# A change to a kernel

A Trainium2 kernel in raw Bass. Each change is traced through the code before it is run; then its result is given, and at the end why.

## The inputs

From the reference program:

~~~python
D_MODEL = 1024
BATCH = 1
SEQ = 256
DEPTH = 2
RMS_EPS = 1e-6
Q_BLOCK = 128
MLA_HEADS = 4
MLA_NOPE = 64
MLA_ROPE = 32
MLA_V = 64
MLA_Q_LORA = 256
MLA_KV_LORA = 128
MLA_WIDTH = MLA_HEADS * MLA_V
ROPE_THETA = 10000.0
GDN_HEADS = 4
GDN_DK = 128
GDN_DV = 128
GDN_CONV = 4
GDN_CHUNK = 64
GDN_WIDTH = GDN_HEADS * GDN_DV
MOBA_HEADS = 4
MOBA_DH = 64
MOBA_BLOCK = 256
MOBA_TOPK = 3
MOBA_WIDTH = MOBA_HEADS * MOBA_DH
T5_BUCKETS = 32
T5_MAX_DIST = 2048
MIX_WIDTH = MLA_WIDTH + GDN_WIDTH + MOBA_WIDTH
IN_SIZES = (
    MLA_Q_LORA, MLA_KV_LORA, MLA_ROPE, MLA_WIDTH,
    GDN_HEADS * GDN_DK, GDN_HEADS * GDN_DK, GDN_WIDTH, GDN_WIDTH,
    GDN_HEADS, GDN_HEADS,
    MOBA_WIDTH, MOBA_WIDTH, MOBA_WIDTH, MOBA_WIDTH,
)
IN_COLS = sum(IN_SIZES)
DEPTH_2 = 4
N_MIXERS = 3
PLE_DIM = 256
D_FF = 2816
EPS = 1e-6
HG_HEADS = 8
HG_DK = D_MODEL // HG_HEADS
HG_DV = D_MODEL // HG_HEADS
HG_CHUNK = 64
ML_HEADS = 4
ML_DQK = D_MODEL // 2 // ML_HEADS
ML_DV = D_MODEL // ML_HEADS
def setup_inputs(seed=0):
    out = dict(first_inputs(seed))
    for name, value in second_inputs(seed + 1).items():
        if name != "x":
            out[name + "_2"] = value
    return out
def setup_inputs(seed=0):
    import zlib
    import numpy as np
    out = dict(_drawn_inputs(seed))
    spreads = {}
    factors = {'norm_w': 3.719,
     'mla_q_norm': 8.0,
     'mla_kv_norm': 8.0,
     'gdn_norm_w': 6.54,
     'hg_lower_bounds_2': 2.766,
     'hg_g_norm_2': 4.325,
     'ml_norm_2': 7.71,
     'sw_q_norm_2': 8.0,
     'sw_k_norm_2': 8.0,
     'sw_sinks_2': 178.112}
    for name, (base, spread) in spreads.items():
        noise = np.random.default_rng([zlib.crc32(name.encode()), seed]).standard_normal(out[name].shape)
        drawn = base * np.exp(spread * noise) if base else spread * noise
        out[name] = __import__('jax').numpy.asarray(drawn.astype(out[name].dtype))
    for name, factor in factors.items():
        out[name] = (out[name] * factor).astype(out[name].dtype)
    return out
~~~

## The kernel

This version passes the check below. Parts that the changes do not touch are left out, as marked.

~~~python
import numpy as np
from contextlib import ExitStack
import concourse.bass as bass
from concourse import mybir
F32 = mybir.dt.float32
F32R = mybir.dt.float32r
ALU = mybir.AluOpType
ACT = mybir.ActivationFunctionType
AX = mybir.AxisListType
P = 128
S = 256
TT = S // P
D = 1024
KD = D // P
# ... lines 15 to 30 left out
    def up(self):
        self.n += 1
        return self.sem, 1
# ... lines 34 to 36 left out
    def made(self, back=0):
        return self.sem, max(self.n - back, 0)
    def at(self, value):
        return self.sem, value
class Kernel:
# ... lines 42 to 44 left out
        self.used = 0
# ... lines 46 to 65 left out
    def lo(self, dve, c, i=0):
# ... lines 67 to 72 left out
    def hi_for(self, act, c):
        self.hi(act, c + AHEAD)
# ... lines 75 to 115 left out
        self.at, self.parts = 0, {}
# ... lines 117 to 122 left out
class Norm:
    def __init__(self, k, gain, squares=KD):
        self.k, self.gain = k, gain
# ... lines 126 to 131 left out
        self.b, self.hi, self.lo, self.free = b, k.xh[b], k.xl[b], k.read_until[b]
# ... lines 133 to 144 left out
    def square(self, act, m, at):
        act.wait_ge(*at)
        act.activation(self.k.xn[:, m, :], self.k.x[:, m, :], ACT.Square).then_inc(self.k("square_made").sem, 1)
    def fold(self, dve):
        k, xn = self.k, self.k.xn
        dve.wait_ge(*k("square_made").at(self.squares))
        dve.tensor_tensor(xn[:, 0:4, :], xn[:, 0:4, :], xn[:, 4:8, :], ALU.add).then_inc(*k("square_step").up())
        dve.wait_ge(*k("square_step").made())
        dve.tensor_tensor(xn[:, 0:2, :], xn[:, 0:2, :], xn[:, 2:4, :], ALU.add).then_inc(*k("square_step").up())
        dve.wait_ge(*k("square_step").made())
        dve.tensor_tensor(xn[:, 0, :], xn[:, 0, :], xn[:, 1, :], ALU.add).then_inc(*k("squares_folded").up())
    def fold_step(self, dve, n):
        fold_six(self.k, dve, n, self.k.xn, self.k("square_made").at(self.squares - KD + (4, 6, 6)[n]), "squares_folded")
    def made(self):
        self.k.take(self.b, self.h0, self.l0, 1)
        self.k.summed = self.tiles, self.k("square_made").at(self.squares)
# ... lines 161 to 172 left out
def norm(k, gain, ahead=False):
    block = k.block
    t = Norm(k, gain, squares=2)
    adds, at, late = k.adds, k.x_at, k.late
    xn, x = k.xn, k.x
# ... lines 178 to 180 left out
    def _(act):
        for m in range(KD):
            t.split_hi(act, m, at[m])
        for j in range(2):
            act.activation(half(xn, j), half(x, j), ACT.Square).then_inc(squares.sem, 1)
# ... lines 186 to 201 left out
class Inner:
    def __init__(self, k, gain, outer):
        self.k, self.gain = k, gain
# ... lines 205 to 207 left out
        def _(dve):
            dve.tensor_tensor(k.both_gains[:, :], gain, outer, ALU.mult).then_inc(*k("both_gains_ready").up())
# ... lines 210 to 292 left out
def ffn(k):
    block = k.block
# ... lines 295 to 315 left out
    def _(pe):
# ... lines 317 to 326 left out
        def first():
# ... lines 328 to 331 left out
            def high(j):
# ... lines 333 to 429 left out
    k.inner = None
# ... lines 431 to 439 left out
    before = xr.made()
# ... lines 441 to 465 left out
def ple(k, layer, next_gain):
    block = k.block
    c0 = k.used
    xr, pl = k("x_ready"), k("p_lo_ready")
    gate, prod = k("ple_gate_ready"), k("ple_gated")
# ... lines 471 to 483 left out
    after = [xr.at(x0 + m + 1) for m in range(KD)]
    @block.tensor
    def _(pe):
# ... lines 487 to 511 left out
        for m in range(2, KD):
            k.wait_chunk(pe, gc(m))
            pe.wait_ge(*(gate.at(g0 + m - 2) if m > 2 else k("misc_free").made()))
# ... lines 515 to 524 left out
    def _(act):
# ... lines 526 to 529 left out
        for m in range(KD):
# ... lines 531 to 533 left out
            act.activation(k.s[:, m % 2, :], out(m), ACT.Sigmoid).then_inc(*gate.up())
# ... lines 535 to 544 left out
    def _(dve):
# ... lines 546 to 549 left out
        for m in range(KD):
# ... lines 551 to 556 left out
            dve.wait_ge(*gate.at(g0 + m + 1))
# ... lines 558 to 577 left out
    def _(act):
        act.wait_ge(*k("logits_ready").made())
        act.dma_start(k.p_all[:, :, :, :], io["p"]).then_inc(*k("p_loaded").up_dma())
# ... lines 581 to 594 left out
    k.xn = k.sb("xn", [P, KD, S])
# ... lines 596 to 604 left out
    k.inner = None
# ... lines 606 to 625 left out
    k.ps_acc = ctx.enter_context(nc.psum_tensor("ps_acc", [P, 4, 2 * S], F32))
# ... lines 627 to 632 left out
    k.block = ctx.enter_context(nc.Block())
    return k
def start(k, io):
    block = k.block
# ... lines 637 to 659 left out
    def _(act):
        act.dma_start(k.vec[:, :], io["vec"]).then_inc(*k("gains_loaded").up_dma())
        x_half(act, 0)
# ... lines 663 to 670 left out
def first_norm(k, gain):
    block = k.block
    t = Norm(k, gain, squares=2)
    at, squares = k.x_at, k("square_made")
    @block.scalar
    def _(act):
# ... lines 677 to 684 left out
        for j in range(2):
            half = slice(4 * j, 4 * j + 4)
            act.activation(k.xn[:, half, :], k.x[:, half, :], ACT.Square).then_inc(squares.sem, 1)
# ... lines 688 to 700 left out
    def _(pe):
        pe.wait_ge(*k("ones_ready").made())
        for _ in range(WARM):
            pe.matmul(k.ps_misc[:, 0:P], k.ones[:, :], k.ones[:, :], start=True, stop=True)
    t.made()
CONSTS = {}
# ... lines 707 to 711 left out
    at = sum(p.shape[1] for p in _parts)
# ... lines 713 to 751 left out
def con(k, name, a=0, b=None):
    lo, hi = CONSTS[name]
# ... lines 754 to 756 left out
def project(k, tiles, kt=KD, first=False, scaled=True, with_rstd=False, side=False, again=False, beside=None, before=None, banks=None, later=False, hi_done=False, within=None, alone=0):
    block, made, up = tools(k)
# ... lines 759 to 770 left out
    s0 = sc.n
    order = [t for t in range(len(tiles)) if scaled and tiles[t][0] != "mul"]
    def reads(engine, eng, split):
        for t, (who, rows, width, work) in enumerate(tiles):
# ... lines 775 to 791 left out
            if engine == "dve" and who == "mul":
# ... lines 793 to 798 left out
                ins.then_inc(*up("product_read_dve"))
# ... lines 800 to 803 left out
            if who == engine:
                if scaled:
                    eng.wait_ge(*sc.at(s0 + order.index(t) + 1))
# ... lines 807 to 818 left out
        def _(dve):
            reads("dve", dve, k.lo_for)
        @block.scalar
        def _(act):
            reads("act", act, k.hi_for)
    else:
        @block.scalar
        def _(act):
            reads("act", act, k.hi_for)
        @block.vector
        def _(dve):
            reads("dve", dve, k.lo_for)
# ... lines 831 to 908 left out
    k.used += n
    if banks:
        return [read[t] for t in range(n)]
    for t in range(n):
        if first and t in (2, 3):
            k.acc_by.append(read[t])
# ... lines 915 to 921 left out
def project_rows(k, dst, cols, wide):
    block, made, up = tools(k)
    c0, per, N = k.used, CH // cols, min(cols, 2 * S)
# ... lines 925 to 928 left out
    def _(act):
        for c in range(n):
            k.hi_for(act, c0 + c)
# ... lines 932 to 948 left out
    def _(dve):
# ... lines 950 to 955 left out
        ins.then_inc(*up("product_read_dve"))
    if not wide:
        k.gu_taken(b, made("product_read_dve"))
        k.slot = 1 - b
    k.used += n
class OutProjection:
    def __init__(self, k, next_gain, inner=None):
        self.k, self.next_gain, self.inner = k, next_gain, inner
        self.at, self.begun, self.banks, self.left, self.c0 = {}, set(), None, [], None
    def split(self, pair):
        self.split_hi(pair)
        self.split_lo(pair)
    def split_hi(self, pair):
        k = self.k
        if not self.at:
            self.b = b = 1 - k.cur
            self.hi, self.lo, self.free = k.xh[b], k.xl[b], k.read_until[b]
        hi, tiles = self.hi, slice(2 * pair, 2 * pair + 2)
        y_at, first = k.y_at[pair], not self.at
        @k.block.scalar
        def _(act):
            if first and self.free:
                act.wait_ge(*k.chunk_done.at(self.free))
            act.wait_ge(*y_at)
            act.activation(hi[:, tiles, :], k.xn[:, tiles, :], ACT.Copy).then_inc(*k("xn_hi_ready").up())
        self.at[pair] = k("xn_hi_ready").made(), None
    def split_lo(self, pair):
        k, hi, lo = self.k, self.hi, self.lo
        tiles, hi_at = slice(2 * pair, 2 * pair + 2), self.at[pair][0]
        @k.block.vector
        def _(dve):
            dve.wait_ge(*hi_at)
            dve.tensor_tensor(lo[:, tiles, :], k.xn[:, tiles, :], hi[:, tiles, :], ALU.subtract)\
               .then_inc(*k("xn_lo_ready").up())
        self.at[pair] = hi_at, k("xn_lo_ready").made()
    def place(self, banks, left=()):
        self.banks, self.left, self.c0 = list(banks), list(left), self.k.used
# ... lines 993 to 1002 left out
    def units(self, pe, n):
        k = self.k
        now, self.left = self.left[:n], self.left[n:]
        for t, j in now:
# ... lines 1007 to 1009 left out
            k.products(pe, self.bank(t), (self.c0 + t) % NS, j * P, P, self.hi[:, j, :], self.lo[:, j, :], first, False)
    def finish(self, pairs):
        k, c0 = self.k, self.c0
        assert not self.left and k.used == c0
        k.read_until[k.cur] = c0
        k.cur, k.xn_hi, k.xn_lo = self.b, self.hi, self.lo
        pr = k("product_read_dve")
        x0 = pr.n
        at = [pr.at(x0 + m + 1) for m in range(KD)]
        pr.n += KD
        nxt, inner = Norm(k, self.next_gain), self.inner
        hi, lo = self.hi, self.lo
        @k.block.tensor
        def _(pe):
            for pair in pairs:
                pe.wait_ge(*self.at[pair][0])
                for j in (2 * pair, 2 * pair + 1):
                    for t in range(4):
                        k.with_hi(pe, self.bank(t), (c0 + t) % NS, j * P, P, hi[:, j, :], self.begin(pe, t))
                pe.wait_ge(*self.at[pair][1])
                for t in range(4):
                    for j in (2 * pair, 2 * pair + 1):
                        done = pair == pairs[-1] and j % 2 == 1
                        mm = k.with_lo(pe, self.bank(t), (c0 + t) % NS, j * P, P, lo[:, j, :], done)
                        if done:
                            mm.then_inc(k.chunk_done.sem, 1)
            for t in range(4, KD):
                k.wait_chunk(pe, c0 + t)
                pe.wait_ge(*at[t - 4])
                for j in range(KD):
                    mm = k.products(pe, self.bank(t), (c0 + t) % NS, j * P, P, hi[:, j, :], lo[:, j, :], j == 0, j == KD - 1)
                mm.then_inc(k.chunk_done.sem, 1)
        def x_parts(act, m):
            nxt.split_hi(act, m, at[m])
            nxt.square(act, m, at[m])
            if inner:
                inner.square(act, m)
        @k.block.scalar
        def _(act):
            for t in range(KD):
                if t < KD - 2:
                    k.hi_for(act, c0 + t)
                if t:
                    x_parts(act, t - 1)
                if t == KD - 2:
                    k.hi_for(act, c0 + t)
            x_parts(act, KD - 1)
            k.hi_for(act, c0 + KD - 1)
        def fold(dve, n):
            nxt.fold_step(dve, n)
            if inner:
                inner.fold_step(dve, n)
        @k.block.vector
        def _(dve):
            k.lo_for(dve, c0)
            for t in range(KD):
                dve.wait_ge(*k.chunk_done.at(c0 + t + 1))
                dve.tensor_tensor(k.x[:, t, :], k.x[:, t, :], self.bank(t), ALU.add).then_inc(pr.sem, 1)
                if t:
# ... lines 1069 to 1075 stand in the diff
            nxt.split_lo(dve, KD - 1)
            fold(dve, 2)
            k.lo_for(dve, c0 + KD - 1)
        k.used += KD
        k.x_at = at
        nxt.made()
        k.inner = inner
        return at[4:]
class Attention:
    def __init__(self, k, n, q, kk, v, scale, bias, gate, y0, slopes=None, sink=None):
        self.k, self.q, self.kk, self.v, self.scale, self.bias = k, q, kk, v, scale, bias
        self.gate, self.y0, self.slopes, self.sink = gate, y0, slopes, sink
        A, H = k.arena, 4
# ... lines 1089 to 1095 left out
    def scores(self):
        block, made, up = tools(self.k)
        for tq in range(2):
            K = P * (tq + 1)
# ... lines 1100 to 1110 left out
    def weights(self):
        block, made, up = tools(self.k)
        for tq in range(2):
            K = P * (tq + 1)
# ... lines 1115 to 1117 left out
            def _(dve):
                dve.wait_ge(*self.scores_at[tq])
                dve.wait_ge(*made("transposed"))
                if self.slopes is None:
# ... lines 1122 to 1131 left out
                if self.sink is not None:
# ... lines 1133 to 1138 left out
            def _(act):
                act.wait_ge(*made("row_max_ready"))
                if self.sink is not None:
# ... lines 1142 to 1147 left out
    def values(self, fill=((), (), ())):
        k = self.k
        block, made, up = tools(k)
        H = 4
        pt0, pt1 = self.pt0, self.pt1
        for tq in range(2):
# ... lines 1154 to 1156 left out
            def _(dve):
                dve.wait_ge(*self.exp_at[tq])
                if self.sink is not None:
# ... lines 1160 to 1165 left out
            if fill[tq]:
                fill[tq]()
# ... lines 1168 to 1194 left out
        copier = block.scalar if self.gate is None else block.vector
        @copier
        def _(eng):
            eng.wait_ge(*made("transposed"))
            misc = k.ps_misc[:, :].rearrange("p (h t) -> p h t", h=H)
            if self.gate is None:
# ... lines 1201 to 1203 left out
        pt1_at = made("misc_free" if self.gate is not None else "pt1_ready")
        if fill[2]:
            fill[2]()
# ... lines 1207 to 1218 left out
        def _(eng):
            eng.wait_ge(*made("heads_ready"))
            heads = k.ps_sum[:, :].rearrange("p (m t) -> p m t", m=2)
            y = k.xn[:, self.y0:self.y0 + 2, :]
            if self.gate is None:
                eng.activation(y, heads, ACT.Copy).then_inc(*up("y_ready"))
            else:
                eng.wait_ge(*made("gate_ready"))
                eng.tensor_tensor(y, heads, self.gate, ALU.mult).then_inc(*up("y_ready"))
        k.y_at[self.y0 // 2] = made("y_ready")
def t5_bias(k, io):
    block, made, up = tools(k)
# ... lines 1231 to 1233 left out
    def _(pool):
        pool.wait_ge(*made("t5_one"))
        pool.wait_ge(*made("t5_table_loaded"))
        pool.wait_ge(*made("latent_spread"))
        pool.tensor_copy(rep.rearrange("p (h r) -> p h r", h=4), k.t5[0:33, :].unsqueeze(2).to_broadcast([33, 4, 32]))            .then_inc(*up("t5_rep"))
    @block.tensor
    def _(pe):
        pe.wait_ge(*made("t5_rep"))
        k.acc_free(pe)
        pe.matmul(k.ps_acc[:, 0, :], rep, con(k, "t5_hot")[0:33, :],
                  start=True, stop=True).then_inc(*up("t5_rows"))
    @block.vector
    def _(dve):
        dve.wait_ge(*made("t5_rows"))
        dve.tensor_copy(rows, k.ps_acc[:, 0, :]).then_inc(*up("acc_read"))
# ... lines 1249 to 1257 left out
def moba_keys(kz, m):
    def work(act, ps):
        act.activation(kz[0:64, 2 * m, :], ps[0:64, 0:S], ACT.Copy)
        return act.activation(kz[64:128, 2 * m + 1, :], ps[64:128, 0:S], ACT.Copy)
    return work
def first_layer(k, v, out, meanwhile=None, between=None):
    if meanwhile is not None:
        first_norm(k, v[:, 0:8])
    block, made, up = tools(k)
    H, TAPS, G = 4, 4, 8
    buf, ident = k.arena.buf, con(k, "ident")
    at = lambda a, n, w=S: buf[:, a:a + n * w].rearrange("p (m t) -> p m t", m=n)
# ... lines 1270 to 1272 left out
    mq, kz, mv, mgate = at(4240, 2), at(4752, 4), at(5776, 2), at(6288, 2)
    kh, qh, v_mla, gate = at(6800, 4), at(7824, 4), at(8848, 2), at(9360, 2)
    roots = k.latent_col[:, :]
    misc, cq, sq, t1 = buf[:, 9872:10128], at(10128, 3), at(10896, 3), at(11664, 4)
    rs, raw = buf[:, 12688:13200], at(14980, 2, S + 4)
    k.arena.clear()
    k.arena.parts.update(att_columns0=buf[:, 4192:4216], logit0_0=buf[:, 10128:10640], logit0_1=buf[:, 10640:11664],
                         pt0=buf[:, 11664:12688], pt1=buf[:, 12688:13200])
# ... lines 1281 to 1286 left out
    latent_gain, conv_w, gain, a_log, dt_bias = v[:, 8:11], v[:, 11:59], v[:, 59:60], v[:, 60:64], v[:, 64:68]
    cos, sin = con(k, "rope")[64:96, :], con(k, "rope")[96:128, :]
    tap, cd = k("first_tap_ready"), k("conv_ready")
    light = lambda dst: ("mul", False, P, dst)
# ... lines 1291 to 1310 left out
    def run(*named, later=False, hi_done=False, within=None):
        taps, plain = {}, []
        for i, (_, t) in enumerate(named):
            if isinstance(t, int):
                taps[i] = (t, convs[0] % 2, tap.n + 1)
                plain.append(light(raw[:, convs[0] % 2, 3:3 + S]))
                convs[0] += 1
                tap.n += 1
            else:
                plain.append(t)
        def before(dve, i):
            if i in taps and tap_end[taps[i][1]]:
                dve.wait_ge(*tap_end[taps[i][1]])
        def beside(eng, engine, i, read):
            if i not in taps:
                return
            t, b, n = taps[i]
# ... lines 1328 to 1339 left out
        c = k.used
        at = project(k, plain, beside=beside, before=before, banks=[bank(b) for b, _ in named], later=later,
                     hi_done=hi_done, within=within)
        for (b, _), w in zip(named, at):
            taken(b, w)
        if not later:
            return at
        def rest(dve, lo=True, taps=True):
            for i in range(len(plain)):
                if lo:
                    k.lo_for(dve, c + i)
                if taps:
# ... lines 1352 to 1356 left out
        def _(act):
            act.wait_ge(*last)
            act.activation(flat(qkv[:, first:end, :]), flat(qkv[:, first:end, :]), ACT.Silu).then_inc(*up("conv_silu_ready"))
    @block.gpsimd
    def _(pool):
        pool.wait_ge(*made("heads_ready"))
        pool.wait_ge(*made("y_ready"))
        pool.memset(raw[:, :, 0:3], 0.0)
        pool.memset(kz, 0.0).then_inc(*up("kz_zero"))
    project(k, [light(cq[:, m, :]) for m in range(3)], first=True, with_rstd=True,
            alone=4 if meanwhile is None else KD)
    c0 = k.used
# ... lines 1369 to 1378 left out
    k.used += 1
    @block.scalar
    def _(act):
        k.hi_for(act, c0)
        act.wait_ge(*made("product_read_dve"))
        act.activation(sq, cq, ACT.Square).then_inc(*up("square_ready"))
        act.preload_act_table_set("natural_log_exp_and_others")
    @block.vector
    def _(dve):
        k.lo_for(dve, c0)
        dve.wait_ge(*k.chunk_done.at(c0 + 1))
        dve.wait_ge(*made("kz_zero"))
        dve.tensor_tensor(misc, k.ps_acc[:, 0, 0:S], k.rstd[:, :], ALU.mult).then_inc(*up("acc_read"))
    run(("g0", 4))
# ... lines 1393 to 1420 left out
    def _(pool):
# ... lines 1422 to 1424 left out
        pool.tensor_copy(rs.rearrange("p (n c) -> p n c", n=4), roots.unsqueeze(2).to_broadcast([P, 4, P]))\
            .then_inc(*up("latent_spread"))
    run(("g1", light(gate[:, 0, :])))
# ... lines 1428 to 1454 left out
    left = [run(("g0", 5), later=True)]
    @block.vector
    def _(dve):
        dve.wait_ge(*k("latent_rows").at(k("latent_rows").n + 1))
        for m in range(3):
            ins = dve.scalar_tensor_tensor(out=sq[:, m, :], in0=cq[:, m, :], scalar=latent_gain[:, m:m + 1],
                                           in1=k.ps_sum[:, (m // 2) * S:(m // 2 + 1) * S], op0=ALU.mult, op1=ALU.mult)
        ins.then_inc(*up("latent_ready"))
        left[0](dve, taps=False)
    @block.tensor
    def _(pe):
        pe.wait_ge(*made("latent_spread"))
        for n in range(4):
            mm = pe.transpose(k.ps_sum[:, n * P:(n + 1) * P], rs[:, n * P:(n + 1) * P], ident)
        mm.then_inc(*up("latent_rows"))
    @block.scalar
# ... lines 1471 to 1486 stand in the diff
        dve.wait_ge(*gate_step.made())
        dve.scalar_tensor_tensor(out=view(g), in0=view(g), scalar=-1.0, in1=g8[:, 8, 0:4].unsqueeze(1).to_broadcast([P, 2, 4]),
# ... lines 1489 to 1496 stand in the diff
    psk = k.ps_acc[:, 2:4, :].rearrange("p j (h t) -> p (j h) t", h=2)
    ps_v, v_free = bank("s1")
    @block.tensor
    def _(pe):
        pe.wait_ge(*made("latent_lo_ready"))
        k.acc_free(pe)
        k.wait_chunk(pe, c1)
        for h in range(H):
            for j in range(2):
                mm = k.products(pe, psq[:, h, :], c1 % NS, j * 512 + h * P, P, k.lat_hi[:, j, :], k.lat_lo[:, j, :],
                                False, j == 1, start=(j == 0 and h % 2 == 0))
# ... lines 1508 to 1523 left out
    k.used += 2
    @block.scalar
    def _(act):
        k.hi_for(act, c1)
        act.wait_ge(*k.chunk_done.at(c1 + 1))
        act.activation(qh[0:64, :, :], psq[0:64, :, :], ACT.Copy)
        k.hi_for(act, c1 + 1)
# ... lines 1531 to 1546 left out
    def _(act):
        act.wait_ge(*made("kz_zero"))
    run(("g0", light(mq[:, 1, :])))
    left = [run(("g1", ("act", False, P, moba_keys(kz, 0))), later=True)]
    @block.tensor
    def _(pe):
        pe.wait_ge(*made("keys_ready"))
    att = Attention(k, 0, lambda h, tq: qh[0:96, h, tq * P:(tq + 1) * P], lambda h, K: kh[0:96, h, 0:K],
                    lambda kt, h: v_mla[:, kt, h * 64:(h + 1) * 64], 96.0 ** -0.5,
                    lambda tq: con(k, "causal", P if tq == 0 else 0).unsqueeze(1).to_broadcast([P, H, P * (tq + 1)]),
                    gate, 0)
    att.scores()
    att.weights()
    scored = made("scores_ready")
    def fill(*named, hi_done=False):
        for n in named:
            left.append(run(n, later=True, hi_done=hi_done))
    def rest(n):
        for _ in range(n):
            block.vector(left.pop(0))
    def silu_gate(dst, at):
        @block.scalar
        def _(act):
            act.wait_ge(*at)
            act.activation(dst, dst, ACT.Silu).then_inc(*up("gate_ready"))
# ... lines 1572 to 1579 stand in the diff
        for later in left:
            later(dve, taps=False)
        for later in left:
            later(dve, lo=False)
    left.clear()
    out.split_lo(0)
    keys_at = made("product_read_act")
    run(("s1", 1))
    conv_silu(4, 8)
    @block.scalar
    def _(act):
        act.wait_ge(*made("conv_silu_ready"))
        act.wait_ge(*scored)
        act.activation(sq_k, flat(qkv[:, 4:8, :]), ACT.Square).then_inc(*up("square_ready"))
# ... lines 1594 to 1596 left out
    values_at = made("product_read_dve")
    run(("s0", 2), ("g0", 3))
    run(("s1", light(z[:, 0, :])))
    conv_silu(0, 4)
    @block.scalar
    def _(act):
        act.wait_ge(*made("conv_silu_ready"))
        act.activation(sq_q, flat(qkv[:, 0:4, :]), ACT.Square).then_inc(*up("square_ready"))
        act.preload_act_table_set("natural_log_exp_and_others")
    squares_at.append(made("square_ready"))
    moba_gate_at = run(("s0", light(mgate[:, 1, :])))[0]
# ... lines 1608 to 1618 left out
    def _(pe):
        k.acc_free(pe)
        pe.wait_ge(*made("logits_ready"))
        sum_half(pe, 0)
    @block.scalar
    def _(act):
# ... lines 1625 to 1630 left out
        k.hi_for(act, k.used)
# ... lines 1632 to 1634 left out
    first_values = run(("g1", 8), later=True, hi_done=True, within=lambda pe: sum_half(pe, 1))
# ... lines 1636 to 1657 left out
    def _(dve):
        first_values(dve, taps=False)
# ... lines 1660 to 1667 left out
        first_values(dve, lo=False)
    @block.scalar
    def _(act):
        act.wait_ge(*made("beta_rows_ready"))
        act.activation(LT, brow, ACT.Copy)
        act.wait_ge(*made("decay_args"))
        act.activation(acc_flat, grow[:, 4 * P:8 * P], ACT.Exp).then_inc(*up("acc_read"))
    @block.vector
    def _(dve):
        rows = lambda m: flat(qkv[:, m:m + 4, :])
        dve.wait_ge(*k("rs_step").made(1))
        dve.tensor_tensor(rows(4), rows(4), rs_k, ALU.mult).then_inc(*up("k_ready"))
    root_q_at = made("rs_step")
    left = [run(("g0", light(z[:, 1, :])), later=True)]
# ... lines 1682 to 1689 left out
    def _(pe):
        pe.wait_ge(*keys_at)
        pe.wait_ge(*values_at)
    @block.vector
    def _(dve):
        dve.wait_ge(*made("t5_loaded"))
    att = Attention(k, 0, lambda h, tq: mq[:, h // 2, tq * P:(tq + 1) * P], lambda h, K: kz[:, h, 0:K],
                    lambda kt, h: mv[:, kt, h * 64:(h + 1) * 64], 64.0 ** -0.5,
                    lambda tq: k.t5b[:, tq, :, 0:P * (tq + 1)], mgate, 6)
    att.scores()
    att.weights()
# ... lines 1701 to 1706 left out
    def key_products():
        fill(("s0", light(z[:, 2, :])))
# ... lines 1709 to 1717 left out
        def _(dve):
            dve.wait_ge(*made("decay_exp"))
            dve.tensor_tensor(LT, LT, ET, ALU.mult).then_inc(*up("L_step"))
    def fill_second():
        silu_gate(mgate, moba_gate_at)
# ... lines 1723 to 1731 left out
        fill(("a2", light(z[:, 3, :])))
    def fill_third():
        @block.vector
        def _(dve):
            queries = flat(qkv[:, 0:4, :])
            dve.wait_ge(*root_q_at)
            dve.scalar_tensor_tensor(out=queries, in0=queries, scalar=128.0 ** -0.5, in1=rs_q,
                                     op0=ALU.mult, op1=ALU.mult).then_inc(*up("q_ready"))
        fill(("a3", 9))
        block.vector(lambda dve: left[0](dve, taps=False))
    att.values(fill=(key_products, fill_second, fill_third))
# ... lines 1743 to 1745 left out
    def _(act):
        act.wait_ge(*z_at)
        act.activation(flat(z), flat(z), ACT.Silu).then_inc(*up("gate_ready"))
# ... lines 1749 to 1789 left out
    def _(dve):
        left[3](dve, lo=False)
        mask_level(dve, 2)
# ... lines 1793 to 1837 left out
    for lv in range(1, LEVELS):
# ... lines 1839 to 1897 left out
        def _(dve):
# ... lines 1899 to 1909 left out
            if lv == 1:
                left[1](dve, taps=False)
                mask_decays(dve)
            if lv == 2:
                left[4](dve, lo=False)
                left[5](dve, lo=False)
# ... lines 1916 to 1918 left out
            if lv == 4:
                mask_level(dve, 6)
                left[2](dve, taps=False)
            if lv == 5:
                scale_queries(dve)
                left[3](dve, taps=False)
            if last:
                left[4](dve, taps=False)
                left[5](dve, taps=False)
# ... lines 1928 to 1934 left out
            def _(act):
                act.preload_act_table_set("natural_log_exp_and_others")
# ... lines 1937 to 1957 left out
    def _(act):
        for j in range(2):
            act.wait_ge(*k("U0_ready").made(1 - j))
            act.activation(U0[:, j * 4 * P:(j + 1) * 4 * P], gu[j], ACT.Copy).then_inc(*up("U0_copied"))
        k.gu_read, k.slot = [made("U0_copied")] * 2, 0
    @block.vector
    def _(dve):
        dve.wait_ge(*made("W_ready"))
        dve.tensor_copy(WT, acc01[:, 0, :]).then_inc(*up("W_copied"))
# ... lines 1967 to 1974 left out
    def _(act):
        act.wait_ge(*made("S_ready"))
        act.activation(ST, acc01[:, 1, :], ACT.Copy).then_inc(*up("S_copied"))
# ... lines 1978 to 1985 left out
    def _(dve):
        dve.wait_ge(*made("WS_ready"))
        dve.tensor_tensor(UN, U0[:, 4 * P:8 * P], acc01[:, 0, :], ALU.subtract).then_inc(*up("U_ready"))
    if between is not None:
        between()
    @block.tensor
    def _(pe):
        pe.wait_ge(*made("q_decayed"))
        for h in range(H):
            pair = acc23[:, h // 2, (h % 2) * S:(h % 2 + 1) * S]
            pe.matmul(pair[:, 0:P], four(U0)[:, h, :], four(AT)[:, h, :], start=(h % 2 == 0), stop=True, skip_group_check=True)
            pe.matmul(pair[:, P:S], h4(ST, h), h4(qg, h), start=False, stop=False, skip_group_check=True)
        pe.wait_ge(*made("U_ready"))
        for h in range(H):
            pair = acc23[:, h // 2, (h % 2) * S:(h % 2 + 1) * S]
            mm = pe.matmul(pair[:, P:S], h4(UN, h), four(AT)[:, 4 + h, :], start=False, stop=True, skip_group_check=True)
# ... lines 2002 to 2006 left out
    head_norm(k, [acc23[:, 0, :], acc23[:, 1, :]], [k("heads_ready").made(1 - j) for j in range(2)], [acc01[:, 0, :], acc01[:, 1, :]],
              bank_of(Y), bank_of(Lm[1]), gain, bank_of(z.rearrange("p m t -> p (m t)")), 2, P)
    @block.tensor
    def _(pe):
        out.units(pe, 5)
    @block.vector
    def _(dve):
        dve.wait_ge(*made("y_ready"))
        dve.tensor_copy(k.tiny[:, 0:1], k.xn[:, 2, 0:1]).then_inc(*up("acc_read"))
# ... lines 2016 to 2019 left out
def head_norm(k, outs, outs_at, sums, sq, rs, gain, gate, y0, width):
    block, made, _ = tools(k)
    sqs, sm, rd, rt, nm, y = (k(name) for name in ("square_ready", "sum_sq_ready", "head_sums_read", "rs_step",
                                                   "norm_step", "y_ready"))
    sq0, sm0, rd0, rt0, nm0 = sqs.n, sm.n, rd.n, rt.n, nm.n
    @block.scalar
    def _(act):
        for j in range(2):
            act.wait_ge(*outs_at[j])
            act.activation(sq(j), outs[j], ACT.Square).then_inc(*sqs.up())
    @block.tensor
    def _(pe):
        for j in range(2):
            pe.wait_ge(*sqs.at(sq0 + j + 1))
            for m in range(2):
                mm = pe.matmul(sums[j][:, m * S:(m + 1) * S], k.ones[:, :], sq(j)[:, m * S:(m + 1) * S],
                               start=(m == 0), stop=True, skip_group_check=True)
            mm.then_inc(*sm.up())
    @block.scalar
    def _(act):
        for j in range(2):
            act.wait_ge(*sm.at(sm0 + j + 1))
# ... lines 2042 to 2058 stand in the diff
    return w.reshape(K // P, P, N // P, P).transpose(2, 1, 0, 3).reshape(N // P, P, -1)
def as_rows(w):
    return w.reshape(-1, P, w.shape[1])
def as_wide(w):
    N = w.shape[1]
    per = CH // N
    return w.reshape(-1, per, P, N).transpose(0, 2, 1, 3).reshape(-1, P, CH)
def filled(chunks):
    n, p, c = chunks.shape
    return chunks if c == CH else np.concatenate([chunks, np.zeros((n, p, CH - c), chunks.dtype)], 2)
def first_chunks(w_in, w_uq, w_ukv, w_out):
    at = np.cumsum([0, 256, 128, 32, 256, 512, 512, 512, 512, 4, 4, 256, 256, 256, 256])
# ... lines 2071 to 2077 left out
    mg, (mq, mk, mgate), z = cols(3), (cols(n) for n in (10, 11, 13)), cols(7)
    conv, mv = as_columns(w_in[:, at[4]:at[7]]), as_wide(part(12))
    q, kk, v = (lambda n: conv[n:n + 1]), (lambda n: conv[4 + n:5 + n]), (lambda n: conv[8 + n:9 + n])
    return [cols(0), cols(1), as_columns(misc), kk(0), mg[0:1], kk(1), mg[1:2], kk(2), mq[0:1], uq,
            filled(w_ukv.reshape(1, P, 512)), mq[1:2], mk[0:1], mgate[0:1], q(0), mk[1:2], kk(3), q(1), mv, q(2), q(3),
            z[0:1], mgate[1:2], v(0), z[1:4], v(1), v(2), v(3), as_columns(w_out)]
# ... lines 2084 to 2092 left out
    block, made, up = tools(k)
# ... lines 2094 to 2097 left out
    def _(dve):
        dve.tensor_reduce(part(4), raw.rearrange("p (l m) -> p m l", l=4), AX.X, ALU.max).then_inc(*up("bounds_step"))
        dve.wait_ge(*made("bounds_step"))
        dve.tensor_tensor(e4.rearrange("p (l m) -> p l m", l=4), raw.rearrange("p (l m) -> p l m", l=4),
                          part(4).unsqueeze(1).to_broadcast([P, 4, KD]), ALU.subtract).then_inc(*up("bounds_step"))
    @block.scalar
    def _(act):
        act.wait_ge(*made("bounds_step"))
        act.activation(e4, e4, ACT.Exp).then_inc(*up("bounds_exp"))
# ... lines 2107 to 2118 left out
def load_masks(k, io):
    lo = CONSTS["levels"][0]
    @k.block.scalar
    def _(act):
        act.wait_ge(*k("y_ready").made())
        act.dma_start(k.const[:, lo:lo + CH], io["const"][:, N_CONST_1:N_CONST_1 + CH]).then_inc(*k("masks_loaded").up_dma())
class Levels:
    def __init__(self, k, g, plain, q, kk, f, f2, at0, at1, rotation):
# ... lines 2127 to 2131 left out
        self.totals, at = [part(f)], g * CH
        for lv in range(1, LEVELS):
            w = CH >> lv
            self.totals.append(f2[:, at:at + w])
# ... lines 2136 to 2150 left out
        up, made = self.k("q_decayed").up, self.k("q_decayed").made
        @self.k.block.vector
        def _(dve):
            dve.wait_ge(*forget_at)
            dve.tensor_tensor(self.q, self.plain, self.f, ALU.mult).then_inc(*up())
        self.q_at = made()
    def prepare(self, lv):
# ... lines 2158 to 2161 left out
        z = k.xn[:, :, :].rearrange("p m t -> p (m t)")[:, self.zn * CH:(self.zn + 1) * CH]
# ... lines 2163 to 2235 left out
        z, zn, at = self.operands[lv]
# ... lines 2237 to 2240 left out
        _, ps, at = self.product[lv]
# ... lines 2242 to 2255 left out
        _, ps, at = self.product["across"]
        @k.block.scalar
        def _(act):
            act.wait_ge(*at)
            act.activation(self.at0[:, self.heads, P:S], self.square(ps), ACT.Copy).then_inc(*k("across_copied").up())
# ... lines 2261 to 2275 left out
        _, ps, at = self.product["turned"]
# ... lines 2277 to 2280 left out
        def _(dve):
            dve.wait_ge(*at)
            dve.wait_ge(*self.copied)
            dve.copy_predicated(self.at1[:, self.heads, :], above, self.square(ps))
            dve.tensor_tensor(mine, mine, upper, ALU.mult).then_inc(*cp.up())
        self.copied = cp.made()
        self.read("turned", self.copied)
def hgrn(k, g_norm, lb, out):
    block, made, up = tools(k)
    A = k.arena
    H = 8
    q, kk, f, f2 = (A(n, H * S) for n in ("q", "k", "f", "f2"))
    v = A("v", 2 * H * P)
    gate = A("gate", H * S)
# ... lines 2295 to 2299 left out
    both = lambda ps: ps[:, 0:S].rearrange("p (t c) -> p t c", t=2)
# ... lines 2301 to 2310 left out
    def _(act):
        act.wait_ge(*made("y_ready"))
        act.wait_ge(*made("acc_read"))
# ... lines 2314 to 2321 left out
        def _(pool):
            for n in range(3):
                pool.wait_ge(*at[n])
                ins = factors(pool, 4 * g + n)
            ins.then_inc(*up("forget_ready"))
        @block.vector
        def _(dve):
            dve.wait_ge(*at[3])
            dve.wait_ge(*made("forget_ready"))
            factors(dve, 4 * g + 3).then_inc(*up("forgets_ready"))
# ... lines 2332 to 2334 left out
    def value_rows(c):
        half, j0 = c // 4, c % 4 * 2
        bank = lambda tt: k.ps_gu[tt][:, :] if half else k.ps_acc[:, 2 + tt, :]
# ... lines 2338 to 2351 left out
        def _(dve):
            k.lo_for(dve, c0)
            if c % 4 == 3:
# ... lines 2355 to 2358 left out
                ins.then_inc(*up("product_read_dve"))
# ... lines 2360 to 2368 left out
        def _(act):
            k.hi_for(act, c)
# ... lines 2371 to 2376 left out
    def _(pe):
        k.acc_free(pe)
# ... lines 2379 to 2428 left out
    def _(act):
        act.preload_act_table_set("natural_log_exp_and_others")
# ... lines 2431 to 2455 left out
    def _(act):
        for j in range(4):
            act.wait_ge(*heads_at[j])
            act.activation(bank_of(q, j), k.ps_acc[:, order[j], :], ACT.Square).then_inc(*up("square_ready"))
            square_at[j] = made("square_ready")
# ... lines 2461 to 2481 left out
        def _(dve):
            dve.wait_ge(*root_at[j])
            dve.tensor_tensor(bank_of(kk, j), bank_of(kk, j), k.ps_acc[:, order[j], :], ALU.mult).then_inc(*up("norm_step"))
        norm_at[j] = made("norm_step")
    def gated(j, gates_at):
        @block.vector
        def _(dve):
# ... lines 2489 to 2491 left out
            pair = k.xn[:, 2 * j:2 * j + 2, :].rearrange("p m t -> p (m t)")
# ... lines 2493 to 2497 left out
    def last_silu(j, at):
        @block.scalar
        def _(act):
            for w in at:
                act.wait_ge(*w)
            act.activation(bank_of(gate, j), bank_of(gate, j), ACT.Silu).then_inc(*up("gate_ready"))
# ... lines 2504 to 2520 left out
    def _(act):
        act.preload_act_table(ACT.Silu)
    gate_at = last_silu(2, [g4, g5])
# ... lines 2524 to 2529 left out
    gate_at = last_silu(3, [g6, g7])
# ... lines 2531 to 2535 left out
def end_mixer(k, out, banks):
    block, made, up = tools(k)
    out.place([(k.ps_gu[n], [k.gu_read[n]]) for n in range(2)] + banks)
    @block.vector
    def _(dve):
        dve.wait_ge(*made("y_ready"))
        dve.wait_ge(*made("end_of_mixer"))
        dve.tensor_copy(k.tiny[:, 15:16], k.xn[:, 7, 0:1]).then_inc(*up("end_of_mixer"))
        dve.wait_ge(*made("end_of_mixer"))
        dve.tensor_copy(k.tiny[:, 14:15], k.xn[:, 7, 0:1]).then_inc(*up("acc_read"))
# ... lines 2546 to 2548 left out
def mlstm(k, b_if, norm_g, out):
    block, made, up = tools(k)
    A = k.arena
    H, G = 4, 8
# ... lines 2553 to 2555 left out
    gate = A("gate", KD * S)
    squares = A("squares", KD * S)
    r, mrow, em, den = (A(n, H * S) for n in ("r", "mrow", "em", "den"))
    w0, s0 = A("w0", H * S), A("s0", H * S)
# ... lines 2560 to 2571 left out
    def _(act):
        act.wait_ge(*made("y_ready"))
        act.wait_ge(*made("acc_read"))
# ... lines 2575 to 2612 left out
    def _(dve):
        dve.wait_ge(*made("mlstm_gate_exp"))
        dve.tensor_tensor(nlf, low, neg, ALU.subtract).then_inc(*up("log_forget_ready"))
    project(k, [("mul", False, P, m(kt, h)) for h in range(2)])
    @block.tensor
    def _(pe):
        pe.wait_ge(*made("log_forget_ready"))
        pe.matmul(k.ps_misc[:, 0:8], upper, nlf, start=True, stop=True, skip_group_check=True)
        pe.matmul(k.ps_misc[:, 4:8], k.ones[:, :], nlf[:, 0:4], start=False, stop=True, skip_group_check=True)\
          .then_inc(*up("gate_columns_ready"))
    @block.vector
    def _(dve):
        dve.wait_ge(*made("gate_columns_ready"))
        dve.tensor_copy(fc, k.ps_misc[:, 0:8])
        dve.tensor_tensor(rc, k.ps_misc[:, 0:8], ig, ALU.add).then_inc(*up("misc_free"))
# ... lines 2628 to 2640 left out
    def _(act):
        act.wait_ge(*k("gate_rows_ready").made(1))
        act.activation(r, k.ps_acc[:, 0:2, :].rearrange("p j c -> p (j c)"), ACT.Copy).then_inc(*up("r_ready"))
# ... lines 2644 to 2673 left out
    def value_rows(c, then=None):
        half, j0 = c // 4, c % 4 * 2
        bank = lambda tt: k.ps_acc[:, 2 + tt, :] if half else (k.ps_sum, k.ps_misc)[tt][:, :]
        c0 = k.used
        @block.scalar
        def _(act):
            k.hi_for(act, c0)
# ... lines 2681 to 2694 left out
        def _(dve):
# ... lines 2696 to 2698 left out
            if c % 4 == 3:
# ... lines 2700 to 2702 left out
                ins.then_inc(*up("product_read_dve"))
# ... lines 2704 to 2771 left out
    def _(dve):
        dve.wait_ge(*made("den_abs"))
        dve.tensor_tensor(den, den, em, ALU.max).then_inc(*up("den_step"))
        dve.wait_ge(*made("den_step"))
        dve.scalar_tensor_tensor(out=den, in0=den, scalar=EPS, in1=den, op0=ALU.mult, op1=ALU.mult).then_inc(*up("den_step"))
# ... lines 2777 to 2792 left out
        def _(dve):
            dve.wait_ge(*sum_at_half[half])
            dve.wait_ge(*den_at)
            dve.scalar_tensor_tensor(out=d, in0=k.ps_gu[half][:, :], scalar=1.0 / 256, in1=d, op0=ALU.mult, op1=ALU.add)\
               .then_inc(*up("head_sums_read"))
        @block.scalar
        def _(act):
            act.wait_ge(*made("head_sums_read"))
            act.activation(d, d, ACT.Ln).then_inc(*up("rs_step"))
            act.wait_ge(*made("rs_step"))
            act.activation(d, d, ACT.Exp, scale=-0.5).then_inc(*up("rs_step"))
        return made("rs_step"), made("head_sums_read")
    norm_at = {}
    def normed(pair, root):
        @block.vector
        def _(dve):
            dve.wait_ge(*head_at[pair // 2])
# ... lines 2810 to 2815 left out
    def gated(pair, gate_at):
        @block.vector
        def _(dve):
            dve.wait_ge(*norm_at[pair])
            dve.wait_ge(*gate_at)
            y = k.xn[:, 2 * pair:2 * pair + 2, :].rearrange("p m t -> p (m t)")
            dve.tensor_tensor(y, y, bank_of(gate, pair), ALU.mult).then_inc(*up("y_ready"))
        k.y_at[pair] = made("y_ready")
    def last_sigmoid(pair, at):
        @block.scalar
        def _(act):
            for w in at:
                act.wait_ge(*w)
            act.activation(bank_of(gate, pair), bank_of(gate, pair), ACT.Sigmoid).then_inc(*up("gate_ready"))
# ... lines 2830 to 2844 left out
    def _(act):
        act.preload_act_table(ACT.Sigmoid)
    out.split_lo(0)
    g5 = gate_tile(5, k.ps_misc, misc_at)
    gate_at = last_sigmoid(2, [g4, g5])
# ... lines 2850 to 2861 left out
    gate_at = last_sigmoid(3, [g6, g7])
# ... lines 2863 to 2870 left out
class Window:
    def __init__(self, k, g, q, kz, v, slopes, sink):
        self.k, self.g, self.q, self.kz, self.v, self.slopes, self.sink = k, g, q, kz, v, slopes, sink
        A = k.arena
# ... lines 2875 to 2885 left out
    def scores(self, *waits):
        k = self.k
        @k.block.tensor
        def _(pe):
            for w in waits:
                pe.wait_ge(*w)
            for tq in range(2):
                K = P * (tq + 1)
# ... lines 2894 to 2933 left out
    def normal(self, tq):
        k, L = self.k, self.logit[tq]
        total, es = self.col(1, tq), self.col(2, tq)
        rs = k("row_sum_ready")
        @k.block.vector
        def _(dve):
            dve.wait_ge(*self.exp_at[tq])
            dve.tensor_tensor(total, total, es, ALU.add).then_inc(*rs.up())
            dve.wait_ge(*rs.made())
            dve.reciprocal(total, total).then_inc(*rs.up())
            dve.wait_ge(*rs.made())
# ... lines 2945 to 2970 left out
    def values(self, ps, free):
# ... lines 2972 to 2988 left out
        def _(act):
            act.wait_ge(*self.heads_at)
            act.activation(k.xn[:, 2 * self.g:2 * self.g + 2, :], self.heads_in.rearrange("p (m t) -> p m t", m=2),
                           ACT.Copy).then_inc(*k("y_ready").up())
        k.y_at[self.g] = self.y_at = k("y_ready").made()
def swa(k, gains, sinks, out):
    block, made, up = tools(k)
    A = k.arena
    q, sq, rs = (A(n, 10 * S).rearrange("p (m t) -> p m t", m=10) for n in ("q", "sq", "rs"))
    kz = A("kz", 4 * S).rearrange("p (h t) -> p h t", h=4)
# ... lines 2999 to 3001 left out
    def _(pool):
        pool.wait_ge(*made("y_ready"))
        pool.wait_ge(*made("acc_read"))
        pool.memset(small, 64 * EPS)
        pool.memset(kz, 0.0).then_inc(*up("kz_zero"))
    @block.scalar
    def _(act):
        act.wait_ge(*made("y_ready"))
        act.wait_ge(*made("acc_read"))
        act.preload_act_table_set("natural_log_exp_and_others")
# ... lines 3012 to 3016 left out
        def _(act):
            act.wait_ge(*read[m])
            act.wait_ge(*read[m + 1])
            act.activation(sq[:, m:m + 2, :], q[:, m:m + 2, :], ACT.Square).then_inc(*up("square_ready"))
# ... lines 3021 to 3032 left out
    def logs(m):
        ps, at = sum_at[m]
        scale, bias = (1.0, small) if m == 8 else (1.0 / 64, k.eps[:, 0:1])
        @block.scalar
        def _(act):
            if m == 8:
                act.wait_ge(*made("kz_zero"))
            act.wait_ge(*at)
            act.activation(flat(rs, m), ps, ACT.Ln, scale=scale, bias=bias).then_inc(*up("rs_step"))
        root_at[m] = made("rs_step")
    def roots(m):
        @block.scalar
        def _(act):
            act.wait_ge(*root_at[m])
            act.activation(flat(rs, m), flat(rs, m), ACT.Exp, scale=-0.5).then_inc(*up("rs_step"))
        root_at[m] = made("rs_step")
    def scaled(m):
        @block.vector
        def _(dve):
            dve.wait_ge(*root_at[m])
            dve.scalar_tensor_tensor(out=q[:, m:m + 2, :], in0=q[:, m:m + 2, :], scalar=gains[:, 0:1],
                                     in1=rs[:, m:m + 2, :], op0=ALU.mult, op1=ALU.mult).then_inc(*up("att_operands"))
# ... lines 3055 to 3111 left out
    def values(g):
        n, ps, free = next_bank()
        w[g].values(ps, free)
        k.gu_taken(n, ("values", g))
# ... lines 3116 to 3214 left out
    at = out.finish((3,))
# ... lines 3216 to 3224 left out
def ple_chunks(w_gate, w_proj):
    gate = as_columns(w_gate)
# ... lines 3227 to 3242 left out
    def _(sp):
        for m in range(KD):
            sp.wait_ge(*k.x_at[m])
            sp.dma_start(out[:, m, :], k.x[:, m, :]).then_inc(*k("stored").up_dma())
        sp.wait_ge(*k("stored").made())
VEC_FIRST, VEC_SECOND = 68, 4 * KD
N_VEC = 2 * VEC_FIRST + KD + 4 * VEC_SECOND + 4 * KD + 2 + (8 + KD) + (2 + 16)
def build(nc, io, out, n_chunks):
    with ExitStack() as ctx:
# ... lines 3252 to 3254 left out
        at = [0]
# ... lines 3256 to 3261 left out
        gain = lambda layer, n: gains[layer][:, n * KD:(n + 1) * KD]
        bounds, hg_norm, ml, sw = vec(4 * KD), vec(2), vec(8 + KD), vec(18)
        first_layer(k, firsts[0], OutProjection(k, firsts[1][:, 0:8]), lambda: t5_bias(k, io), lambda: lower_bounds(k, bounds))
        inner = Inner(k, final, gain(0, 0))
# ... lines 3266 to 3335 left out
~~~

## The check

Each version is built for the chip and then run in the instruction-level simulator with its race detector on. The run must end, and the outputs must be finite and agree with the reference within bounds. A version can fail by a data race, a semaphore race, a deadlock, NaN or inf, wrong values, a read of memory that it has not written, or a refusal by the build. The simulator fills memory that was never written with NaN and refuses most reads of bytes that still belong to an earlier tile.

## Change 1, to the kernel above

~~~diff
--- before.py
+++ after.py
@@ -1069,7 +1069,7 @@
                     nxt.split_lo(dve, t - 1)
                 if 0 < t < KD - 2:
                     k.lo_for(dve, c0 + t)
-                if t == 5:
+                if t == (KD - 1 if inner else 5):
                     fold(dve, 0)
             k.lo_for(dve, c0 + KD - 2)
             fold(dve, 1)
@@ -1471,16 +1471,21 @@
     def _(act):
         act.wait_ge(*made("latent_ready"))
         act.activation(k.lat_hi[:, :, :], sq, ACT.Copy).then_inc(*up("latent_hi_ready"))
+    left.append(run(("g1", light(gate[:, 1, :])), later=True))
+    gate_at = made("product_read_dve")
     @block.vector
     def _(dve):
         dve.wait_ge(*made("latent_hi_ready"))
         dve.tensor_tensor(k.lat_lo[:, :, :], sq, k.lat_hi[:, :, :], ALU.subtract).then_inc(*up("latent_lo_ready"))
-    left.append(run(("g1", light(gate[:, 1, :])), later=True))
-    gate_at = made("product_read_dve")
     @block.vector
     def _(dve):
         left[0](dve, lo=False)
-        left[1](dve)
+        left[1](dve, taps=False)
+    if meanwhile is not None:
+        meanwhile()
+    @block.vector
+    def _(dve):
+        left[1](dve, lo=False)
         dve.wait_ge(*made("gate_exp"))
         dve.scalar_tensor_tensor(out=g, in0=aa, scalar=0.0, in1=low, op0=ALU.max, op1=ALU.add).then_inc(*gate_step.up())
         dve.tensor_scalar(beta, beta, 1.0, None, ALU.add).then_inc(*gate_step.up())
@@ -1489,8 +1494,6 @@
                                  op0=ALU.mult, op1=ALU.mult)
         dve.reciprocal(beta, beta).then_inc(*gate_step.up())
     gates_at = gate_step.made()
-    if meanwhile is not None:
-        meanwhile()
     run(("g0", 6), ("g1", light(mq[:, 0, :])))
     c1 = k.used
     psq = k.ps_acc[:, 0:2, :].rearrange("p j (h t) -> p (j h) t", h=2)
@@ -1572,8 +1575,13 @@
     def fill_second():
         rest(2)
         silu_gate(gate, gate_at)
-        fill(("a1", ("act", False, P, moba_keys(kz, 1))))
-    att.values(fill=(lambda: fill(("s0", light(mgate[:, 0, :])), ("a0", 0)), fill_second, lambda: fill(("a2", 7))))
+        high.append(k.used)
+        fill(("a1", ("act", False, P, moba_keys(kz, 1))), hi_done=True)
+    def fill_third():
+        block.scalar(lambda act: k.hi_for(act, high[0]))
+        fill(("a2", 7))
+    high = []
+    att.values(fill=(lambda: fill(("s0", light(mgate[:, 0, :])), ("a0", 0)), fill_second, fill_third))
     out.split_hi(0)
     @block.vector
     def _(dve):
@@ -2042,17 +2050,18 @@
             act.activation(rs(j), sums[j], ACT.Ln, scale=1.0 / width, bias=k.eps[:, 0:1]).then_inc(*rd.up())
             act.wait_ge(*rd.at(rd0 + j + 1))
             act.activation(rs(j), rs(j), ACT.Exp, scale=-0.5).then_inc(*rt.up())
+    pair = lambda j: k.xn[:, y0 + 2 * j:y0 + 2 * j + 2, :].rearrange("p m t -> p (m t)")
     @block.vector
     def _(dve):
+        dve.wait_ge(*made("gate_ready"))
         for j in range(2):
+            dve.wait_ge(*outs_at[j])
+            dve.scalar_tensor_tensor(out=pair(j), in0=outs[j], scalar=gain, in1=gate(j), op0=ALU.mult, op1=ALU.mult)\
+               .then_inc(*nm.up())
+        for j in range(2):
+            dve.wait_ge(*nm.at(nm0 + j + 1))
             dve.wait_ge(*rt.at(rt0 + j + 1))
-            dve.tensor_tensor(rs(j), rs(j), outs[j], ALU.mult).then_inc(*nm.up())
-            dve.wait_ge(*nm.at(nm0 + j + 1))
-            if j == 0:
-                dve.wait_ge(*made("gate_ready"))
-            pair = k.xn[:, y0 + 2 * j:y0 + 2 * j + 2, :].rearrange("p m t -> p (m t)")
-            dve.scalar_tensor_tensor(out=pair, in0=rs(j), scalar=gain, in1=gate(j), op0=ALU.mult, op1=ALU.mult)\
-               .then_inc(*y.up())
+            dve.tensor_tensor(pair(j), pair(j), rs(j), ALU.mult).then_inc(*y.up())
             k.y_at[y0 // 2 + j] = y.made()
 def as_columns(w):
     K, N = w.shape
~~~

### Trace

1. The hunks, in order.
- H1, `finish`: `fold(dve, 0)` moves from t = 5 to t = 7 when `inner` is set. It touches `k.xn`, `square_made` and the inner fold.
- H2, `first_layer`: `run(("g1", light(gate[:, 1, :])), later=True)` and `gate_at` move above the `lat_lo` subtract. `left[1](dve)` splits into a lo part and a taps part, with `meanwhile()` between them. It touches bank g1, `product_read_dve` and the chunk lo split.
- H3: the old call of `meanwhile()` after `gates_at` is removed.
- H4: the hi split of the `a1` chunk is deferred from `fill_second` to `fill_third` (`hi_done=True`, list `high`). It touches the ACT queue order and the hi counter.
- H5, `head_norm`: VectorE first writes `pair(j) = outs[j]·gain·gate(j)`, then multiplies by `rs(j)`. It touches PSUM `outs[j]`, `k.xn`, `norm_step` and `y_ready`.

2. H1. Could `fold(dve, 0)` wait on something that stands behind it? It waits for `square_made.at(squares - KD + 4)`, the squares of tiles 0..3, and these need `at[0..3]`. With `inner` set, the fold now stands at t = 7, after the adds for tiles 0..7 have been issued. `fold(dve, 1)` follows directly, so the order 0, 1, 2 is kept. ACT's `x_parts(act, m)` waits on `at[m]`, which VectorE increments before the fold, so no cycle forms on the printed lines. `fold_six` is left out.

3. H2 and H3, counters. `gate_at = made("product_read_dve")` still follows its `run` directly, so its value is unchanged. `latent_hi_ready` is incremented above the VectorE wait in both versions. `left[0](dve, lo=False)` still follows `left[0](dve, taps=False)`.

4. H2, `meanwhile` = `t5_bias` runs earlier. Its Pool copy waits on `t5_one`, `t5_table_loaded` and `latent_spread`, and `latent_spread` was incremented earlier in the source. PE waits on `t5_rep` and `acc_free`, then writes `ps_acc[:, 0, :]`. VectorE copies after `t5_rows` and increments `acc_read`. The later PE user of `psq` calls `k.acc_free(pe)` below, so it counts that increment. On PE, the g1 products precede the t5 matmul in both versions. On VectorE, the read of g1 and the lo split precede the `t5_rows` wait. The gate instructions now stand behind the t5 copy, and none of the t5 waits names `gate_step`. The addresses of `rep` and `rows` are left out.

5. H4, meaning of `hi_for`. It is `self.hi(act, c + AHEAD)`, so it splits a chunk ahead, not chunk c itself. Let the `a1` chunk be c = `high[0]`, with `k.used` read before `fill`. The ACT order becomes: read of a1 (`moba_keys`), the `pt0` copies after the tq loop, `hi_for(c)`, `hi_for(c+1)` from `fill(("a2", 7))`. The hi splits keep ascending order.

6. H4, who needs hi of chunk c + AHEAD? PE needs it when it reaches that chunk, at the earliest in `fill(("a2", 7))`, which comes after the deferred call in the source. VectorE's lo split for c sits in `left`, and runs after `att.values` in `later(dve, taps=False)`, below the deferred call. `rest(2)` in `fill_second` pops earlier entries only. The name `high` is bound before `att.values` runs the closures. `fill[2]()` is called once, after the tq loop. The value of AHEAD and the body of `hi` are left out; the printed order shows no cycle.

7. H5, call site. `outs = [acc23[:, 0, :], acc23[:, 1, :]]` and `sums = acc01[:, j, :]`. The PE block writes `pair = acc23[:, h // 2, (h % 2) * S:(h % 2 + 1) * S]`, which is 2·256 = 512 fp32 per j. `ps_acc` is `[P, 4, 2 * S]` F32, so each `outs[j]` is one whole 2 KiB bank over all 128 partitions. The views `acc01` and `acc23` are defined in left-out lines, but they are matmul targets and therefore PSUM.

8. H5, old order on `outs[j]`. ACT runs `act.wait_ge(*outs_at[j])` and then `activation(sq(j), outs[j], ACT.Square)`, incrementing `sqs`. PE sums after `sqs.at(sq0 + j + 1)`. ACT runs Ln after `sm`, then Exp, which increments `rt`. VectorE read `outs[j]` only after `rt.at(rt0 + j + 1)`. That chain placed the VectorE read after the Square had completed.

9. H5, new order. VectorE runs `dve.wait_ge(*made("gate_ready"))`, `dve.wait_ge(*outs_at[j])`, then `scalar_tensor_tensor(out=pair(j), in0=outs[j], ...)`. Does either wait order it against ACT's Square of the same bank? `gate_ready` is last incremented by the Silu on `z`, which is issued on ACT long before `head_norm`. No increment of it follows the Squares. `outs_at[j]` is `heads_ready.made(1 - j)`, the very value ACT waits for. For j = 0, both engines are released by the same increment and read bank `acc23[:, 0, :]`, 512 columns each. For j = 1, both move on to `acc23[:, 1, :]` behind the same value. The wait on `rt` now comes only in the second loop, after both PSUM reads.

10. Could an earlier VectorE instruction hold the read back? The last printed one before `head_norm` is the `UN` subtract, which PE needs before `heads_ready`. `between()` = `lower_bounds` waits on its own counters. None of these waits on `square_ready` at `sq0 + 1`, since that increment is only made inside `head_norm`. The Trainium skill, page "PSUM — Partial Sum Buffer", states that a ScalarE read and a VectorE read of one bank and quadrant at once raise the collision error and return wrong data, reads against reads included. The two reads are unordered, so this is a bank conflict.

11. H5, the rest. The operands are legal: one PSUM tensor input, `gain` as a `[P, 1]` scalar, and `gate(j)` in SBUF. The product (outs·gain·gate)·rs equals the old (rs·outs·gain)·gate up to rounding. The in-place second multiply waits on `nm.at(nm0 + j + 1)`, which takes the values nm0+1 and nm0+2, and on `rt`. `y_ready` rises twice as before.

12. H5, earlier write of `k.xn` tiles 2..5. Among the prior readers, those of the folded squares in `xn[:, 0, :]` and the pair splits of tiles 0, 1 and 6, 7 do not overlap tiles 2..5. The norm's use of those tiles ended before the projections whose results lead to `heads_ready`. The release `tensor_copy(k.tiny...)` with `acc_read` waits on `y_ready`, which follows both PSUM reads through `nm`.

13. Weighing. H1 to H4 close on the printed lines, with some bodies unseen. H5 removes the `rt` wait in front of the VectorE read of `outs[j]`. This leaves ScalarE's Square and VectorE's multiply on the same PSUM bank behind one shared semaphore value, unordered on every schedule, first in layer 0. The forecast is a PSUM bank conflict reported as a data race.

Verdict before the run: it fails with a data race (chance of passing: 10 in 100).

### Result

The version failed with a data race.

~~~text
PsumBankConflict: PSUM bank conflict (core 0): Activation READ(ps_acc) and the earlier DVE READ(ps_acc) both use PSUM bank 4, partitions 0-31, and nothing orders them: the earlier instruction is DVE instruction #215 and engine Activation is only synchronized with DVE instructions through #208.
Prior Instruction I-2815 : DVE TensorScalarPtr wait:S[heads_ready]>=3 out=[dt.float32@xn_set+512:[[2048, 128], [1, 512]]] in=[dt.float32@ps_acc_set+1024:[[2048, 128], [1, 512]], dt.float32@vec_set+59:[[340, 128], [1, 1]], dt.float32@arena_set:[[15500, 128], [1, 512]]] op0=AluOpType.mult reverse0=False op1=AluOpType.mult reverse1=False apply_transpose=False is_tensor_scalar_addr=False is_scalar_tensor_tensor=True is_tensor_tensor_scan=False negate_second_output=False  update:S[norm_step]++1
Current Instruction I-2790 : ACT Activation wait:S[heads_ready]>=3 out=[dt.float32@arena_set+4240:[[15500, 128], [1, 512]]] in=[dt.float32@ps_acc_set+1024:[[2048, 128], [1, 512]], 0, 1, 0] func=ActivationFunctionType.Square  update:S[square_ready]++1
~~~

## Trying a fix

Steps 9 and 10 found it: I-2815, the DVE `scalar_tensor_tensor`, and I-2790, the ACT `Square`, both wait only on `heads_ready` >= 3, the j = 0 value, and read `ps_acc_set+1024`, bank 4. The DVE read must wait for the Square's own increment, `sq0 + j + 1`.

~~~diff
--- before.py
+++ after.py
@@ -2056,5 +2056,5 @@
         dve.wait_ge(*made("gate_ready"))
         for j in range(2):
-            dve.wait_ge(*outs_at[j])
+            dve.wait_ge(*sqs.at(sq0 + j + 1))
             dve.scalar_tensor_tensor(out=pair(j), in0=outs[j], scalar=gain, in1=gate(j), op0=ALU.mult, op1=ALU.mult)\
                .then_inc(*nm.up())
~~~

`square_ready` at `sq0 + j + 1` rises when Square j ends, and Square j waited on `outs_at[j]`, so the new wait covers both PE's writes and ACT's read, for j = 0 and j = 1. ACT needs nothing from the VectorE loop before its Squares, so no cycle forms. Counts stay unchanged. The remaining risk is a second fault in parts not yet simulated, such as the moved `fold(dve, 0)` with `inner` set. Chance of passing: 86 in 100.

The patched version passed the check.

The pass confirms that waiting for each Square orders the two reads of both banks. It cures the fault: the overlap that collided is given up, and the dropped `outs_at[j]` wait is implied by the Square's. No hunk was tested alone, and the patched version was not run on a chip.

## Why change 1 failed

The deciding rule comes from the Trainium skill, page "PSUM — Partial Sum Buffer": two engines on one bank and quadrant at once collide, read against read included. In the passing kernel VectorE's read stood behind `rt.at(rt0 + j + 1)`, which follows the Square through `sqs`, `sm`, Ln and Exp. By that page, where the two reads overlap, a chip would report status 1004 and the colliding reads would mostly return wrong data (not run).

The trace in hindsight. Steps 9 and 10 decided it. At least two details are inexact, and neither of these two bears on the verdict. Step 2 says that `fold(dve, 1)` follows directly, but `k.lo_for(dve, c0 + KD - 2)` stands between the two folds; the order 0, 1, 2 still holds. Step 10 calls the `UN` subtract the last printed VectorE instruction before `head_norm`, but the printed instructions of `between()`, which it names next, come after it in the queue. Step 7 inferred the bank from left-out views; the message confirms 512 fp32 of `ps_acc` over 128 partitions. Steps 2, 4, 5, 6 and 10 rested on left-out bodies (`fold_six`, `rep` and `rows`, `AHEAD`, `hi`, the end of `lower_bounds`), and step 12 on an unprinted ordering of earlier `k.xn` readers. The patched version keeps H1 to H4 and the early write of `k.xn` unchanged, apart from when that write may start, so those doubts close for the simulator's check only. The trace named no second fault, and the run showed none.

To carry over. When a change moves a PSUM read on VectorE above a wait, check whether that wait also ordered it after ScalarE's read of the same bank and quadrant; two readers released by the producer's semaphore alone are unordered, and one of them must wait for the other's completion, directly or through a chain of waits as `rt` gave. The same holds for any two accesses of different engines to one bank and quadrant.
